# A change to a kernel

A Trainium2 kernel in raw Bass. Each change is traced through the code before it is run; then its result is given, and at the end why.

## The inputs

From the reference program:

~~~python
D_MODEL = 1024
BATCH = 1
SEQ = 512
DEPTH = 2
DEC_BATCH = 8
DEC_SEQ = 8
PAST_LEN = 4096
PAGE_SIZE = 128
N_META = 16
N_MIXERS = 2
SC_WIDTH = 3
CF_WIDTH = 31
D_SC = D_MODEL
D_CF = D_MODEL
N_GROUPS = 4
EXPERTS_PER_GROUP = 8
N_EXPERTS = N_GROUPS * EXPERTS_PER_GROUP
TOP_K = 2
D_EXPERT = D_MODEL // 4
ALPHA = float((2 * DEPTH) ** 0.25)
BETA = float((8 * DEPTH) ** -0.25)
N_A = (DEPTH + 1) // 2
N_B = DEPTH // 2
LN_EPS = 1e-5
kernel_name = "hybrid_shortconv_conformer_hmoe_step"
_drawn_inputs = setup_inputs
def setup_inputs(seed: int = 0) -> dict:
    key = jax.random.key(seed)
    ks = jax.random.split(key, 32)
    f32 = jnp.float32
    nrm = lambda k, shape, s: jax.random.normal(k, shape, f32) * s
    d, F = D_MODEL, D_EXPERT
    return {
        "x_prompt": nrm(ks[0], (BATCH, SEQ, d), 1.0),
        "x_sample": nrm(ks[1], (DEC_BATCH, DEC_SEQ, d), 1.0),
        "state_conv_a": nrm(ks[2], (N_A, DEC_BATCH, SC_WIDTH - 1, D_SC), 1.0),
        "state_conv_b": nrm(ks[3], (N_B, DEC_BATCH, CF_WIDTH - 1, D_CF), 1.0),
        "meta_tokens": nrm(ks[4], (N_META, d), 1.0),
        "sc_w_in": nrm(ks[5], (N_A, d, 3 * D_SC), d ** -0.5),
        "sc_conv_w": nrm(ks[6], (N_A, SC_WIDTH, D_SC), SC_WIDTH ** -0.5),
        "sc_w_out": nrm(ks[7], (N_A, D_SC, d), BETA * D_SC ** -0.5),
        "cf_w_pw1": nrm(ks[8], (N_B, d, 2 * D_CF), d ** -0.5),
        "cf_b_pw1": nrm(ks[9], (N_B, 2 * D_CF), 0.02),
        "cf_conv_w": nrm(ks[10], (N_B, CF_WIDTH, D_CF), CF_WIDTH ** -0.5),
        "cf_conv_b": nrm(ks[11], (N_B, D_CF), 0.02),
        "cf_ln_g": 1.0 + nrm(ks[12], (N_B, D_CF), 0.02),
        "cf_ln_b": nrm(ks[13], (N_B, D_CF), 0.02),
        "cf_w_pw2": nrm(ks[14], (N_B, D_CF, d), BETA * D_CF ** -0.5),
        "cf_b_pw2": nrm(ks[15], (N_B, d), 0.02),
        "ln1_g": 1.0 + nrm(ks[16], (DEPTH, d), 0.02),
        "ln1_b": nrm(ks[17], (DEPTH, d), 0.02),
        "ln2_g": 1.0 + nrm(ks[18], (DEPTH, d), 0.02),
        "ln2_b": nrm(ks[19], (DEPTH, d), 0.02),
        "rt_group_w": nrm(ks[20], (DEPTH, d, N_GROUPS), d ** -0.5),
        "rt_group_b": nrm(ks[21], (DEPTH, N_GROUPS), 0.01),
        "rt_expert_w": nrm(ks[22], (DEPTH, d, N_EXPERTS), d ** -0.5),
        "rt_expert_b": nrm(ks[23], (DEPTH, N_EXPERTS), 0.01),
        "moe_w_gate": nrm(ks[24], (DEPTH, N_EXPERTS, d, F), d ** -0.5),
        "moe_w_up": nrm(ks[25], (DEPTH, N_EXPERTS, d, F), d ** -0.5),
        "moe_w_down": nrm(ks[26], (DEPTH, N_EXPERTS, F, d), BETA * F ** -0.5),
    }
def setup_inputs(seed=0):
    import zlib
    import numpy as np
    out = dict(_drawn_inputs(seed))
    spreads = {}
    factors = {'cf_conv_b': 5.497,
     'cf_ln_g': 17.641,
     'cf_ln_b': 37.373,
     'cf_b_pw2': 16.217,
     'rt_group_b': 114.414,
     'rt_expert_b': 6.693}
    for name, (base, spread) in spreads.items():
        noise = np.random.default_rng([zlib.crc32(name.encode()), seed]).standard_normal(out[name].shape)
        drawn = base * np.exp(spread * noise) if base else spread * noise
        out[name] = __import__('jax').numpy.asarray(drawn.astype(out[name].dtype))
    for name, factor in factors.items():
        out[name] = (out[name] * factor).astype(out[name].dtype)
    return out
~~~

## The kernel

This version passes the check below. Parts that the changes do not touch are left out, as marked.

~~~python
from contextlib import ExitStack
import concourse.bass as bass
from concourse import mybir
# ... lines 4 to 9 stand in the diff
AX = mybir.AxisListType.X
P = 128
BANK = 512
ALPHA = 4.0 ** 0.25
LN_EPS = 1e-5
def build_decoder_step(nc, x_prompt, x_sample, state_a, state_b, meta, sc_w_in, sc_conv_w, sc_w_out,
# ... lines 16 to 18 left out
    _, SEQ, D = x_prompt.shape
    NS, DS, _ = x_sample.shape
    META = meta.shape[0]
    DEPTH, E, _, F = w_gate.shape
    G = rg_w.shape[2]
    EG = E // G
    KA, KB = sc_conv_w.shape[1], cf_conv_w.shape[1]
    HA, HB = KA - 1, KB - 1
    NP = META + SEQ
    T = NP + NS * DS
    NT = -(-T // P)
    ROWS = [min(P, T - t * P) for t in range(NT)]
    C = D // P
    HALF = T // 2
    PH = NP - HALF
    assert NP > HALF and NP - (NT - 1) * P == META and T % 2 == 0 and HALF <= BANK
    WA = HA + NP
    LA = WA + NS * (HA + DS)
    WB = HB + NP
    LB = WB + NS * (HB + DS)
    SA = HA + NS * HA
    SB = HB + NS * DS
    PAIRS = 2 * T
    XROWS = PAIRS + P
    TILES = (PAIRS - E) // P + E
# ... lines 44 to 50 stand in the diff
    with ExitStack() as ctx:
        def sb(name, shape, dt=F32):
            return ctx.enter_context(nc.sbuf_tensor(name, shape, dt))
        def sem(name):
            return ctx.enter_context(nc.semaphore(name))
        ps = ctx.enter_context(nc.psum_tensor("ps", [P, 8, BANK], F32))
        B_TURN, B_RANK, B_LOGIT = 6, 4, 5
# ... lines 58 to 70 stand in the diff
        rw = sb("rw", [P, DEPTH, C, G + E])
        rb = sb("rb", [P, DEPTH, G + E])
        ones16 = sb("ones16", [P, P], BF16)
        before16 = sb("before16", [P, P], BF16)
        pick16 = sb("pick16", [P, NT, E], BF16)
        ident = sb("ident", [P, P])
        ones = sb("ones", [P, P])
# ... lines 78 to 94 left out
        tab = sb("tab", [1, 3 * TAB + E + 1], I32)
# ... lines 96 to 98 left out
        u_in = [work[:, i * LA:(i + 1) * LA] for i in range(2)]
        c_sb = [work[:, 2 * LA + i * T:2 * LA + (i + 1) * T] for i in range(2)]
        acc_a = work[:, 2 * LA + 2 * T:2 * LA + 2 * T + LA - HA]
# ... lines 102 to 107 stand in the diff
        silu_sb = work[:, 3 * D:3 * D + F]
        hid = work[:, 3 * D + F:3 * D + 2 * F]
# ... lines 110 to 116 left out
        r_pos = work[:, 1024:1024 + 2 * NT * E].rearrange("p (i t e) -> p i t e", t=NT, e=E)
        vrows = work[0:NV, 0:P]
# ... lines 119 to 126 stand in the diff
        def bias_a(j): return cvec[:, KA * C + j:KA * C + j + 1]
        def bias_g(j): return cvec[:, KA * C + C + j:KA * C + C + j + 1]
        def conv_b(j): return cvec[:, KA * C + 2 * C + j:KA * C + 2 * C + j + 1]
        def cln_g(j): return cvec[:, KA * C + 3 * C + j:KA * C + 3 * C + j + 1]
        def cln_b(j): return cvec[:, KA * C + 4 * C + j:KA * C + 4 * C + j + 1]
        def cf_tap(k, j): return cvec[:, NV + k * C + j:NV + k * C + j + 1]
        h_turn = h[:].rearrange("p t (q k) -> p t k q", k=C)
        def seqs(ap, width):
            return ap.rearrange("p (s w) -> p s w", w=width)
        h_loaded = [sem(f"h_loaded{t}") for t in range(NT)]
        rows_loaded = sem("rows_loaded")
# ... lines 138 to 142 left out
        iota_made = sem("iota_made")
# ... lines 144 to 150 stand in the diff
        h_turned = sem("h_turned")
        hT_act, hT_dve = sem("hT_act"), sem("hT_dve")
        q_done = sem("q_done")
# ... lines 154 to 160 stand in the diff
        state_turned, state_act, state_out = sem("state_turned"), sem("state_act"), sem("state_out")
        proj_done, z_done = sem("proj_done"), sem("z_done")
        h_scaled = sem("h_scaled")
# ... lines 164 to 172 left out
        L = range(DEPTH)
# ... lines 174 to 182 left out
        y_done = [sem(f"y_done{l}") for l in L]
# ... lines 184 to 190 left out
        NWIN, NWOUT = C // WIN_BLOCKS, 2
        NPW, NPW2 = -(-C // PW_BLOCKS), 2
# ... lines 193 to 198 stand in the diff
        ring_gu = ring[:].rearrange("p (s u k c) -> p s u k c", s=SLOTS, u=3, k=C)
        ring_dn = ring[:].rearrange("p (s u k d) -> p s u k d", s=SLOTS, u=3, k=FK)
# ... lines 201 to 204 left out
        def _(sp):
            given = [0] * SLOTS
            def load_mixer(n, pieces):
                for dst, src in pieces:
                    sp.dma_start(dst, src).then_inc(slot_loaded[n % SLOTS], 16)
                    given[n % SLOTS] += 16
            def mixer_pieces(layer, i):
                n = SEQ_MIX[layer] + i
                s = slot(n)
                if layer == 0 and i < NWIN:
                    w = WIN_BLOCKS * P
                    v = s[:, 0:C * 3 * w].rearrange("p (k g c) -> p k g c", k=C, g=3)
                    src = sc_w_in[0].rearrange("(p k) (g c) -> p k g c", k=C, g=3)
# ... lines 218 to 228 left out
            def expert_pieces(layer, n, e):
                s = slot(n)
                u = C * F
                e1 = bass.ds(e, 1)
                return [(s[:, 0:u], w_gate[layer, e1].rearrange("e (p k) f -> p (e k f)", k=C)),
                        (s[:, u:2 * u], w_up[layer, e1].rearrange("e (p k) f -> p (e k f)", k=C)),
                        (s[:, 2 * u:3 * u], w_down[layer, e1].rearrange("e (p k) d -> p (e k d)", k=FK))]
            def pass_on(n):
                sp.wait_ge(slot_loaded[n % SLOTS], given[n % SLOTS])
                sp.sem_inc(weights_ready, 1)
            for layer in L:
                if layer > 0:
                    sp.wait_ge(tab_ready, layer)
                for i in range(MIX_SLOTS[layer] + SLOTS):
# ... lines 243 to 246 left out
                    if m >= 0:
                        if layer > 0 and m < SEQ_MIX[layer]:
                            e = m - SEQ_EXP[layer - 1]
                            upto = sp.value_load(tab[0:1, 2 * TAB + e:2 * TAB + e + 1], min_val=0, max_val=TILES)
                            sp.wait_ge(y_done[layer - 1], upto + 1)
                        else:
                            used = sum(MIX_SLOTS[:layer]) + m - SEQ_MIX[layer] + 1
                            sp.wait_ge(mixer_slots_used, used)
# ... lines 255 to 261 stand in the diff
                        load_mixer(n, expert_pieces(layer, n, i - MIX_SLOTS[layer]))
                sp.wait_ge(tab_ready, layer + 1)
                base = list(given)
                with sp.Fori(1, E // SLOTS) as g:
                    for r in range(SLOTS):
# ... lines 267 to 269 left out
                        sp.wait_ge(slot_loaded[behind], sofar)
                        sp.sem_inc(weights_ready, 1)
                        upto = sp.value_load(tab[0:1, bass.ds(g * SLOTS + (2 * TAB + r - SLOTS), 1)],
                                             min_val=0, max_val=TILES)
                        sp.wait_ge(y_done[layer], upto + 1)
                        for dst, src in expert_pieces(layer, n, g * SLOTS + r):
# ... lines 276 to 281 stand in the diff
                sp.wait_ge(ln_done, NT * (2 * DEPTH - 1) + t + 1)
# ... lines 283 to 285 left out
                sp.dma_start(y_prompt[0, r0:r0 + hi - lo, :], h[lo:hi, t, :]).then_inc(out_stored, 16)
                if t == NT - 1:
                    sp.dma_start(y_sample.rearrange("s t d -> (s t) d"), h[META:ROWS[t], t, :]).then_inc(out_stored, 16)
            sp.wait_ge(out_stored, 16 * (NT + 1))
        @block.scalar
        def _(act):
# ... lines 292 to 298 left out
            at = 0
            for v in (sc_conv_w[0].rearrange("k (j c) -> (k j) c", c=P),
# ... lines 301 to 304 left out
                n = v.shape[0]
# ... lines 306 to 315 stand in the diff
                act.dma_start(rw[:, l, :, G:G + E], re_w[l].rearrange("(p k) e -> p k e", k=C)).then_inc(router_loaded, 16)
                act.dma_start(rb[:, l, 0:G], rg_b[l].partition_broadcast(P)).then_inc(router_loaded, 16)
                act.dma_start(rb[:, l, G:G + E], re_b[l].partition_broadcast(P)).then_inc(router_loaded, 16)
            act.dma_start(new_b_sample[0, :, 0:HB - DS, :], state_b[0, :, DS:HB, :]).then_inc(state_out, 16)
# ... lines 320 to 324 left out
            act.wait_ge(zeros_made, 1)
            for l in L:
                act.dma_start(xs[l][PAIRS:XROWS, :], stage[:]).then_inc(pads_stored, 16)
# ... lines 328 to 335 stand in the diff
                t, n = m % NT, ROWS[m % NT]
                act.wait_ge(var_ready, m + 1)
                nc.scalar.activation(sd[0:n, t, 0:1], mv[0:n, t, 1:2], ACT.Sqrt, bias=eps[0:n, 0:1]).then_inc(sd_ready, 1)
# ... lines 339 to 341 left out
            def state_rows(layer, n):
                act.wait_ge(state_turned, layer + 1)
                if layer == 0:
                    act.wait_ge(pads_stored, 32)
                else:
                    act.wait_ge(h_scaled, NT * 2 * layer + NT)
                for i in range(2):
                    last = nc.scalar.copy(stage[0:n, i * DH:(i + 1) * DH], ps[0:n, 4 + i, :])
                last.then_inc(state_act, 1)
                act.wait_ge(state_act, layer + 1)
            def experts(l):
# ... lines 353 to 360 left out
                def copy_xT(s):
                    act.wait_ge(x_turned[l], s + 1)
                    src = ps[:, B_TURN, :].rearrange("p (k n) -> p k n", n=P)
# ... lines 364 to 401 left out
                act.sem_inc(ys_complete, 1)
            for t in range(NT):
                copy_hT(t)
            act.wait_ge(rows_turned, 1)
            nc.scalar.copy(cvec[:], ps[:, 0, 0:NV + KB * C])
# ... lines 407 to 413 stand in the diff
                pair = 2 * ((3 * j) % 4)
                nc.scalar.copy(c_sb[j % 2].rearrange("p (a n) -> p a n", a=2),
                               ps[:, pair:pair + 2, 0:HALF]).then_inc(c_copied, 1)
            state_rows(0, SA)
            act.dma_start(new_a_prompt[0, 0], stage[0:HA, :]).then_inc(state_out, 16)
            act.dma_start(new_a_sample[0].rearrange("s r d -> (s r) d"), stage[HA:SA, :]).then_inc(state_out, 16)
            for layer in L:
# ... lines 421 to 444 left out
                if layer == DEPTH - 1:
# ... lines 446 to 471 stand in the diff
                for j in range(C):
# ... lines 473 to 477 left out
        def _(pool):
            done = [0]
# ... lines 480 to 492 left out
            for dst, base in ((iota_e, 0), (iota_s, 0), (iota_m, -64)):
# ... lines 494 to 499 stand in the diff
                    for t in range(NT):
# ... lines 501 to 517 stand in the diff
                    for c in range(2):
# ... lines 519 to 533 left out
        def _(pe):
            pe.wait_ge(consts_made, 3)
            pe.wait_ge(zeros_made, 1)
            def turn_h(m):
                t, n = m % NT, ROWS[m % NT]
                if m >= 1:
                    pe.wait_ge(hT_act, m)
                    pe.wait_ge(hT_dve, m)
                for k in range(C):
# ... lines 543 to 558 stand in the diff
                if t >= 2:
                    pe.wait_ge(z_done, 2 * NT * layer + 2 * (t - 1))
                for half in range(2):
                    w = slot(n0 + half)[:, 0:C * DH].rearrange("p (j n) -> p j n", j=C)
                    pe.wait_ge(weights_ready, n0 + half + 1)
# ... lines 564 to 567 left out
            def route(layer, t):
                n = ROWS[t]
                m = NT * (2 * layer + 1) + t
                pe.wait_ge(hT_act, m + 1)
# ... lines 572 to 578 stand in the diff
                for t in range(NT + 1):
                    if t < NT:
                        project(layer, t)
                    if t == NT - 1:
                        pe.wait_ge(proj_done, 2 * NT * (layer + 1))
                        pe.sem_inc(mixer_slots_used, 2)
# ... lines 585 to 656 left out
                down(last, False)
# ... lines 658 to 691 stand in the diff
            last.then_inc(state_turned, 1)
            pe.wait_ge(a_mixed, C)
# ... lines 694 to 699 left out
            pe.wait_ge(hT_act, 3 * NT)
            pe.wait_ge(hT_dve, 3 * NT)
# ... lines 702 to 726 stand in the diff
            last.then_inc(state_turned, 1)
            for j in range(C):
                if j == 0:
# ... lines 730 to 738 stand in the diff
            experts(1)
        @block.vector
        def _(dve):
            done = [0]
            def step(ins):
                done[0] += 1
                ins.then_inc(step_s, 1)
                dve.wait_ge(step_s, done[0])
# ... lines 747 to 750 left out
            nc.vector.memset(scan[:], 0.0)
# ... lines 752 to 760 stand in the diff
                    ins = nc.vector.bn_stats(bn[0:n, t, i, :], h[0:n, t, i * DH:(i + 1) * DH])
                step(ins)
                nc.vector.bn_aggr(mv[0:n, t, :], bn[0:n, t].rearrange("p a b -> p (a b)")).then_inc(var_ready, 1)
            def ln_rstd(m):
# ... lines 765 to 767 left out
                nc.vector.tensor_scalar(sd[0:n, t, 2:3], mv[0:n, t, 0:1], sd[0:n, t, 1:2], -1.0, ALU.mult,
                                        ALU.mult).then_inc(rstd_ready, 1)
# ... lines 770 to 933 left out
            def combine(layer):
# ... lines 935 to 956 left out
                if layer == 0:
                    copy_hT(3 * NT - 2)
# ... lines 959 to 977 stand in the diff
                dve.wait_ge(q_done, 3 * j + 2)
                nc.vector.tensor_tensor(u[:, HA:HA + HALF], ps[:, pair, 0:HALF], c[:, 0:HALF], ALU.mult)
                nc.vector.tensor_tensor(u[:, HA + HALF:WA], ps[:, pair + 1, 0:PH], c[:, HALF:NP], ALU.mult)
                ins = nc.vector.tensor_tensor(seqs(u[:, WA:LA], HA + DS)[:, :, HA:HA + DS],
# ... lines 982 to 987 stand in the diff
                    step(nc.vector.scalar_tensor_tensor(out=acc_a, in0=u[:, k:k + w], scalar=sc_tap(k, j), in1=acc_a,
                                                        op0=ALU.mult, op1=ALU.add))
                dve.wait_ge(q_done, 3 * j + 3)
                pair = 2 * ((3 * j + 2) % 4)
# ... lines 992 to 997 left out
                ins.then_inc(a_mixed, 1)
# ... lines 999 to 1002 left out
            dve.wait_ge(y_stored[0], (last_tile(dve) + 1) * 32)
# ... lines 1004 to 1014 stand in the diff
                        (u[:, HB:HB + HALF], ps[:, pair, 0:HALF], sg[:, 0:HALF]),
                        (u[:, HB + HALF:WB], ps[:, pair + 1, 0:PH], sg[:, HALF:NP]),
                        (seqs(u[:, WB:LB], HB + DS)[:, :, HB:HB + DS], seqs(ps[:, pair + 1, PH:HALF], DS),
                         seqs(sg[:, NP:T], DS))):
                    ins = nc.vector.scalar_tensor_tensor(out=out, in0=in0, scalar=bias_a(j), in1=in1,
# ... lines 1020 to 1040 stand in the diff
            ins.then_inc(mean_ready, 1)
            dve.wait_ge(mean_ready, 1)
            for j in range(C):
                nc.vector.tensor_tensor(mixT[:, j, :], mixT[:, j, :], mean_sb, ALU.subtract).then_inc(centred, 1)
            dve.wait_ge(csd_ready, 1)
            step(nc.vector.reciprocal(mean_sb, rstd_sb))
            dve.wait_ge(squared, C)
            for j in range(C):
                nc.vector.tensor_tensor(mixT[:, j, :], mixT[:, j, :], mean_sb, ALU.mult).then_inc(normed, 1)
# ... lines 1050 to 1057 left out
def kernel(**inputs):
# ... lines 1059 to 1064 left out
    for name in _INS:
        a = _np.ascontiguousarray(inputs[name])
        arrays[f"in_{name}_dram"] = a
        args.append(nc.dram_tensor(f"in_{name}_dram", a.shape, _mybir.dt.from_np(a.dtype), kind="ExternalInput").ap())
# ... lines 1069 to 1071 left out
    for i, shape in enumerate(outs):
        args.append(nc.dram_tensor(f"out_{i}_dram", shape, _mybir.dt.float32, kind="ExternalOutput").ap())
# ... lines 1074 to 1076 left out
~~~

## The check

Each version is built for the chip and then run in the instruction-level simulator with its race detector on. The run must end, and the outputs must be finite and agree with the reference within bounds. A version can fail by a data race, a semaphore race, a deadlock, NaN or inf, wrong values, a read of memory that it has not written, or a refusal by the build. The simulator fills memory that was never written with NaN and refuses most reads of bytes that still belong to an earlier tile.

## Change 1, to the kernel above

~~~diff
--- before.py
+++ after.py
@@ -4,6 +4,7 @@
 ALU = mybir.AluOpType
 ACT = mybir.ActivationFunctionType
 F32 = mybir.dt.float32
+F32R = mybir.dt.float32r
 I32 = mybir.dt.int32
 U32 = mybir.dt.uint32
 BF16 = mybir.dt.bfloat16
@@ -44,7 +45,7 @@
     TAB = 48
     assert TAB >= TILES + 2 and PAIRS > 2 * P
     SLOT = 3 * C * F
-    SLOTS = 4
+    SLOTS = 3
     WIN_BLOCKS = 2
     PW_BLOCKS = 3
     DH = D // 2
@@ -58,13 +59,18 @@
         B_GU, B_HIDT, B_Y = 0, 1, 2
         ring = sb("ring", [P, SLOTS * SLOT])
         h = sb("h", [P, NT, D])
-        hT = sb("hT", [P, C, T])
+        hT_hi = sb("hT_hi", [P, C, T], F32R)
+        hT_lo = sb("hT_lo", [P, C, T], F32R)
+        KC = C // 2
+        w_hi = sb("w_hi", [P, 2, KC, P], F32R)
+        w_lo = sb("w_lo", [P, 2, KC, P], F32R)
+        DIAGS = 8
+        diag = sb("diag", [P, DIAGS, P])
         mixT = sb("mixT", [P, C, T])
         work = sb("work", [P, 4640])
         stage = sb("stage", [P, D])
         lnp = sb("lnp", [P, 2, D])
         hist_a = sb("hist_a", [P, C, NS * HA])
-        hist_b = sb("hist_b", [P, C, NS * HB])
         keep = sb("keep", [P, C, SB])
         NV = KA * C + 2 * C + 3 * C
         cvec = sb("cvec", [P, NV + KB * C])
@@ -102,6 +108,16 @@
         glu = [work[:, i * LB:(i + 1) * LB] for i in range(4)]
         sig = [work[:, 4 * LB + i * T:4 * LB + (i + 1) * T] for i in range(2)]
         mean_sb, rstd_sb = sig
+        squares = [work[:, i * T:(i + 1) * T] for i in range(4)]
+        PE_CONVS = (1, 4)
+        DVE_CONVS = [j for j in range(C) if j not in PE_CONVS]
+        glu_of = {j: glu[i % 2] for i, j in enumerate(DVE_CONVS)} | {j: glu[2 + i] for i, j in enumerate(PE_CONVS)}
+        CUT = 20
+        PLAN_B = [("P", 0), ("P", 1), ("P", 2), ("P", 3), ("C", 1, 0, CUT), ("P", 4), ("P", 5), ("C", 1, CUT, KB),
+                  ("P", 6), ("P", 7), ("C", 4, 0, KB)]
+        assert C == 8
+        NHB = NS * HB // 2
+        hb_rows = work[0:NHB, 2 * LB:2 * LB + D]
         x_rows = work[:, 0:D]
         xT = work[:, D:2 * D].rearrange("p (k n) -> p k n", n=P)
         y_rows = work[:, 2 * D:3 * D]
@@ -119,8 +135,6 @@
         KBR = KB * C // 2
         cfrows = [work[0:KBR, P * (1 + i):P * (2 + i)] for i in range(2)]
         harows = work[0:NS * HA, 3 * P:3 * P + D]
-        NHB = NS * HB // 2
-        hbrows = [work[0:NHB, 3 * P + D * (1 + i):3 * P + D * (2 + i)] for i in range(2)]
         xs = [nc.dram_tensor(f"x_sorted{l}", (XROWS, D), F32).ap() for l in range(DEPTH)]
         ys = [nc.dram_tensor(f"y_sorted{l}", (XROWS, D), F32).ap() for l in range(DEPTH)]
         def sc_tap(k, j): return cvec[:, k * C + j:k * C + j + 1]
@@ -144,7 +158,11 @@
         zeros_made = sem("zeros_made")
         rows_turned = sem("rows_turned")
         rows_act = sem("rows_act")
-        rows_dve = sem("rows_dve")
+        w_hi_ready, w_lo_ready, w_used = sem("w_hi_ready"), sem("w_lo_ready"), sem("w_used")
+        diag_ready, diag_used = sem("diag_ready"), sem("diag_used")
+        pe_conv_done, pe_conv_read = sem("pe_conv_done"), sem("pe_conv_read")
+        hist_loaded, hist_turned, hist_read = sem("hist_loaded"), sem("hist_turned"), sem("hist_read")
+        squares_used = sem("squares_used")
         slot_loaded = [sem(f"slot_loaded{i}") for i in range(SLOTS)]
         weights_ready = sem("weights_ready")
         mixer_slots_used = sem("mixer_slots_used")
@@ -154,7 +172,7 @@
         c_copied, cv_done, a_mixed = sem("c_copied"), sem("cv_done"), sem("a_mixed")
         kept = sem("kept")
         g_done = sem("g_done")
-        sig_done, glu_done, hist_put = sem("sig_done"), sem("glu_done"), sem("hist_put")
+        sig_done, glu_done, b_step = sem("sig_done"), sem("glu_done"), sem("b_step")
         conv_step, conv_done = sem("conv_step"), sem("conv_done")
         sums_done, mean_ready, centred, squared = sem("sums_done"), sem("mean_ready"), sem("centred"), sem("squared")
         vars_done, csd_ready, normed, b_mixed = sem("vars_done"), sem("csd_ready"), sem("normed"), sem("b_mixed")
@@ -193,6 +211,24 @@
         MIX_SLOTS = [NWIN + NWOUT, NPW + NPW2]
         SEQ_MIX = [0, MIX_SLOTS[0] + E]
         SEQ_EXP = [MIX_SLOTS[0], MIX_SLOTS[0] + E + MIX_SLOTS[1]]
+        class Product:
+            def __init__(self, index, n, col, pitch, frees):
+                self.index, self.n, self.col, self.pitch, self.frees = index, n, col, pitch, frees
+        def products(layer):
+            out = []
+            for j in range(C):
+                per = WIN_BLOCKS if layer == 0 else PW_BLOCKS
+                nb = min(per, C - j // per * per)
+                groups = 3 if layer == 0 else 2
+                for r in range(groups):
+                    out.append(Product(groups * j + r, SEQ_MIX[layer] + j // per, (r * nb + j % per) * P,
+                                       groups * nb * P, r == groups - 1 and j % per == nb - 1))
+            return out
+        PRODUCTS = [products(0), products(1)]
+        SPLITS = [0, 2 * len(PRODUCTS[0])]
+        def raw_chunk(p, c):
+            w = ring[:, (p.n % SLOTS) * SLOT:(p.n % SLOTS) * SLOT + C * p.pitch].rearrange("p (k c) -> p k c", k=C)
+            return w[:, c * KC:(c + 1) * KC, p.col:p.col + P]
         LAG = 2
         def slot(n):
             return ring[:, (n % SLOTS) * SLOT:(n % SLOTS + 1) * SLOT]
@@ -255,7 +291,7 @@
                     if n == 1:
                         for t in range(NT):
                             sp.wait_ge(h_loaded[t], 16 if 0 < t < NT - 1 else 32)
-                        sp.wait_ge(rows_loaded, 16 * 10)
+                        sp.wait_ge(rows_loaded, 16 * 8)
                     if i < MIX_SLOTS[layer]:
                         load_mixer(n, mixer_pieces(layer, i))
                     else:
@@ -276,6 +312,12 @@
                             sp.dma_start(dst, src).then_inc(slot_loaded[n % SLOTS], 16)
                 for r in range(SLOTS):
                     given[r] = base[r] + 48 * (E // SLOTS - 1)
+                for e in range(E // SLOTS * SLOTS, E):
+                    n = SEQ_EXP[layer] + e
+                    pass_on(n - LAG)
+                    upto = sp.value_load(tab[0:1, 2 * TAB + e - SLOTS:2 * TAB + e - SLOTS + 1], min_val=0, max_val=TILES)
+                    sp.wait_ge(y_done[layer], upto + 1)
+                    load_mixer(n, expert_pieces(layer, n, e))
             for i in range(LAG):
                 pass_on(SEQ_EXP[-1] + E - LAG + i)
             for t in range(NT):
@@ -306,10 +348,9 @@
                 act.dma_start(vrows[at:at + n, :], v).then_inc(rows_loaded, 16)
                 at += n
             taps = cf_conv_w[0].rearrange("k (j c) -> (k j) c", c=P)
-            hb = state_b[0].rearrange("s r d -> (s r) d")
+            hb_dram = state_b[0].rearrange("s r d -> (s r) d")
             for i in range(2):
                 act.dma_start(cfrows[i], taps[i * KBR:(i + 1) * KBR, :]).then_inc(rows_loaded, 16)
-                act.dma_start(hbrows[i], hb[i * NHB:(i + 1) * NHB, :]).then_inc(rows_loaded, 16)
             act.dma_start(harows, state_a[0].rearrange("s r d -> (s r) d")).then_inc(rows_loaded, 16)
             for l in L:
                 act.dma_start(rw[:, l, :, 0:G], rg_w[l].rearrange("(p k) g -> p k g", k=C)).then_inc(router_loaded, 16)
@@ -328,8 +369,20 @@
             def copy_hT(m):
                 t, n = m % NT, ROWS[m % NT]
                 act.wait_ge(h_turned, m + 1)
-                src = ps[:, B_TURN, :].rearrange("p (k n) -> p k n", n=P)[:, :, 0:n]
-                nc.scalar.copy(hT[:, 0:C // 2, t * P:t * P + n], src).then_inc(hT_act, 1)
+                for i in range(1 if m // NT % 2 else 2):
+                    src = ps[:, B_TURN + i, :].rearrange("p (k n) -> p k n", n=P)[:, :, 0:n]
+                    if m // NT % 2:
+                        last = nc.scalar.copy(xT[:, 0:KC, 0:n], src)
+                    else:
+                        last = nc.scalar.copy(hT_hi[:, i * KC:(i + 1) * KC, t * P:t * P + n], src)
+                last.then_inc(hT_act, 1)
+            def split_hi(layer, p):
+                act.wait_ge(weights_ready, p.n + 1)
+                for c in range(2):
+                    i = SPLITS[layer] + 2 * p.index + c
+                    if i >= 2:
+                        act.wait_ge(w_used, i - 1)
+                    nc.scalar.copy(w_hi[:, i % 2], raw_chunk(p, c)).then_inc(w_hi_ready, 1)
             def scale_h(t, signal):
                 nc.scalar.mul(h[0:ROWS[t], t, :], h[0:ROWS[t], t, :], ALPHA).then_inc(signal, 1)
             def normalise(m):
@@ -407,7 +460,11 @@
             nc.scalar.copy(hist_a[:].rearrange("p c n -> p (c n)"), ps[:, 1, 0:C * NS * HA]).then_inc(rows_act, 1)
             for t in range(NT):
                 scale_h(t, h_scaled)
-            for j in range(C):
+            for p in PRODUCTS[0]:
+                split_hi(0, p)
+                if p.index % 3 != 1:
+                    continue
+                j = p.index // 3
                 act.wait_ge(q_done, 3 * j + 1)
                 if j >= 2:
                     act.wait_ge(cv_done, j - 1)
@@ -446,26 +503,57 @@
                     continue
                 act.wait_ge(ln_done, (i + 2) * NT)
                 load_ln_params(i + 2)
-                for j in range(C):
-                    if j >= 4:
-                        act.wait_ge(conv_done, j - 3)
-                        act.wait_ge(kept, C + j - 3)
-                    else:
-                        act.wait_ge(zeros_made, 2)
-                    dst = seqs(glu[j % 4][:, WB:LB], HB + DS)[:, :, 0:HB]
-                    nc.scalar.copy(dst, hist_b[:, j, :].rearrange("p (s r) -> p s r", r=HB)).then_inc(hist_put, 1)
+                def load_history(i):
+                    act.dma_start(hb_rows, hb_dram[i * NHB:(i + 1) * NHB, :]).then_inc(hist_loaded, 16)
+                def read_history(i):
+                    act.wait_ge(hist_turned, i + 1)
+                    for b in range(2):
+                        last = nc.scalar.copy(mixT[:, 4 * b:4 * b + 4, i * NHB:(i + 1) * NHB],
+                                              ps[:, 6 + b, 0:4 * NHB].rearrange("p (j n) -> p j n", n=NHB))
+                    last.then_inc(hist_read, 1)
+                def sigmoid(j):
                     act.wait_ge(g_done, 2 * j + 1)
                     if j >= 2:
                         act.wait_ge(glu_done, j - 1)
                     pair = 2 * ((2 * j) % 3)
                     nc.scalar.activation(sig[j % 2].rearrange("p (a n) -> p a n", a=2), ps[:, pair:pair + 2, 0:HALF],
                                          ACT.Sigmoid, bias=bias_g(j)).then_inc(sig_done, 1)
+                def read_conv(i):
+                    j = PE_CONVS[i]
+                    act.wait_ge(pe_conv_done, i + 1)
+                    nc.scalar.activation(mixT[:, j, :].rearrange("p (a n) -> p a n", a=2), ps[:, 6:8, 0:HALF],
+                                         ACT.Identity, bias=conv_b(j)).then_inc(pe_conv_read, 1)
+                load_history(0)
+                unread = []
+                convs_ended = 0
+                for what in PLAN_B:
+                    if what[0] == "C":
+                        if what[3] == KB:
+                            unread.append(convs_ended)
+                            convs_ended += 1
+                        continue
+                    j = what[1]
+                    split_hi(1, PRODUCTS[1][2 * j])
+                    if j == 1:
+                        read_history(1)
+                    for i in unread:
+                        read_conv(i)
+                    unread = []
+                    split_hi(1, PRODUCTS[1][2 * j + 1])
+                    if j == 0:
+                        read_history(0)
+                        load_history(1)
+                    sigmoid(j)
+                for i in unread:
+                    read_conv(i)
                 state_rows(1, SB)
                 act.dma_start(new_b_prompt[0, 0], stage[0:HB, :]).then_inc(state_out, 16)
                 act.dma_start(new_b_sample[0, :, HB - DS:HB, :], stage[HB:SB, :]).then_inc(state_out, 16)
                 for j in range(C):
                     act.wait_ge(centred, j + 1)
-                    nc.scalar.activation(hT[:, j, :], mixT[:, j, :], ACT.Square).then_inc(squared, 1)
+                    if j >= 4:
+                        act.wait_ge(squares_used, j - 3)
+                    nc.scalar.activation(squares[j % 4], mixT[:, j, :], ACT.Square).then_inc(squared, 1)
                 act.wait_ge(vars_done, 1)
                 nc.scalar.activation(rstd_sb.rearrange("p (a n) -> p a n", a=2), ps[:, 6:8, 0:HALF], ACT.Sqrt,
                                      bias=eps[:, 0:1], scale=1.0 / D).then_inc(csd_ready, 1)
@@ -494,6 +582,15 @@
                 n = dst.shape[1]
                 step(nc.gpsimd.iota(dst[:].bitcast(I32), pattern=[[1, n]], base=base, channel_multiplier=0))
                 nc.gpsimd.tensor_copy(dst[:], dst[:].bitcast(I32)).then_inc(iota_made, 1)
+            def split_lo(layer, p):
+                for c in range(2):
+                    i = SPLITS[layer] + 2 * p.index + c
+                    pool.wait_ge(w_hi_ready, i + 1)
+                    nc.gpsimd.tensor_tensor(w_lo[:, i % 2], raw_chunk(p, c), w_hi[:, i % 2].bitcast(F32),
+                                            ALU.subtract).then_inc(w_lo_ready, 1)
+                if p.frees:
+                    pool.wait_ge(w_lo_ready, i + 1)
+                    pool.sem_inc(mixer_slots_used, 1)
             for layer in L:
                 if layer == 1:
                     pool.wait_ge(b2_loaded, 16)
@@ -501,17 +598,22 @@
                         n = ROWS[t]
                         pool.wait_ge(h_mul, t + 1)
                         nc.gpsimd.tensor_tensor(h[0:n, t, :], h[0:n, t, :], stage[0:n, :], ALU.add).then_inc(h_scaled, 1)
-                for j in range(C):
-                    if layer == 0:
-                        pool.wait_ge(cv_done, j + 1)
-                        nc.gpsimd.tensor_copy(keep[:, j, 0:HA], u_in[j % 2][:, NP:WA])
-                        nc.gpsimd.tensor_copy(keep[:, j, HA:SA].rearrange("p (s r) -> p s r", r=HA),
-                                              seqs(u_in[j % 2][:, WA:LA], HA + DS)[:, :, DS:DS + HA]).then_inc(kept, 1)
-                    else:
-                        pool.wait_ge(glu_done, j + 1)
-                        nc.gpsimd.tensor_copy(keep[:, j, 0:HB], glu[j % 4][:, NP:WB])
-                        nc.gpsimd.tensor_copy(keep[:, j, HB:SB].rearrange("p (s r) -> p s r", r=DS),
-                                              seqs(glu[j % 4][:, WB:LB], HB + DS)[:, :, HB:HB + DS]).then_inc(kept, 1)
+                if layer == 0:
+                    for p in PRODUCTS[0]:
+                        split_lo(0, p)
+                else:
+                    made = 0
+                    for what in PLAN_B:
+                        if what[0] == "P":
+                            split_lo(1, PRODUCTS[1][2 * what[1]])
+                            split_lo(1, PRODUCTS[1][2 * what[1] + 1])
+                            continue
+                        for k in range(what[2], what[3]):
+                            if made >= DIAGS:
+                                pool.wait_ge(diag_used, made - DIAGS + 1)
+                            nc.gpsimd.tensor_scalar(diag[:, made % DIAGS, :], ident[:], cf_tap(k, what[1]), None,
+                                                    ALU.mult).then_inc(diag_ready, 1)
+                            made += 1
                 pool.wait_ge(pos_ready, layer + 1)
                 for t in range(NT):
                     n = ROWS[t]
@@ -543,16 +645,24 @@
                     last = nc.tensor.transpose(ps[:, B_TURN + k // 4, (k % 4) * P:(k % 4) * P + n],
                                                h_turn[0:n, t, k, :], ident[0:n, 0:n])
                 last.then_inc(h_turned, 1)
-            def product_T(n_slot, col, pitch, pair, done, release):
-                w = slot(n_slot)[:, 0:C * pitch].rearrange("p (k c) -> p k c", k=C)
-                for k in range(C):
-                    for a in range(2):
-                        last = nc.tensor.matmul(ps[:, pair + a, 0:HALF], w[:, k, col:col + P],
-                                                hT[:, k, a * HALF:(a + 1) * HALF], start=(k == 0), stop=(k == C - 1))
+            def product_T(layer, p, pair, done):
+                for c in range(2):
+                    i = SPLITS[layer] + 2 * p.index + c
+                    pe.wait_ge(w_hi_ready, i + 1)
+                    pe.wait_ge(w_lo_ready, i + 1)
+                    for kc in range(KC):
+                        k = c * KC + kc
+                        for w, x in ((w_hi, hT_hi), (w_hi, hT_lo), (w_lo, hT_hi)):
+                            for a in range(2):
+                                last = nc.tensor.matmul(ps[:, pair + a, 0:HALF], w[:, i % 2, kc, :],
+                                                        x[:, k, a * HALF:(a + 1) * HALF],
+                                                        start=(k == 0 and w is w_hi and x is hT_hi),
+                                                        stop=(k == C - 1 and w is w_lo))
+                    if c == 0:
+                        last.then_inc(w_used, 1)
                 last.then_inc(done, 1)
-                if release:
-                    pe.wait_ge(done, release)
-                    pe.sem_inc(mixer_slots_used, 1)
+                pe.wait_ge(done, p.index + 1)
+                pe.sem_inc(w_used, 1)
             def project(layer, t):
                 n = ROWS[t]
                 n0 = SEQ_MIX[layer] + MIX_SLOTS[layer] - 2
@@ -572,7 +682,7 @@
                 pe.wait_ge(hT_dve, m + 1)
                 w = G + E
                 for k in range(C):
-                    last = nc.tensor.matmul(ps[0:n, B_LOGIT, t * w:(t + 1) * w], hT[:, k, t * P:t * P + n],
+                    last = nc.tensor.matmul(ps[0:n, B_LOGIT, t * w:(t + 1) * w], xT[:, k, 0:n],
                                             rw[:, layer, k, :], start=(k == 0), stop=(k == C - 1))
                 last.then_inc(logits_done, 1)
             def mixer_tail(layer):
@@ -658,34 +768,22 @@
             for t in range(NT):
                 pe.wait_ge(h_loaded[t], 16 if 0 < t < NT - 1 else 32)
                 turn_h(t)
-            pe.wait_ge(rows_loaded, 16 * 10)
+            pe.wait_ge(rows_loaded, 16 * 8)
             nc.tensor.transpose(ps[:, 0, 0:NV], vrows, ident[0:NV, 0:NV])
             for i in range(2):
                 nc.tensor.transpose(ps[:, 0, NV + i * KBR:NV + (i + 1) * KBR], cfrows[i], ident[0:KBR, 0:KBR])
             for j in range(C):
                 n = NS * HA
-                nc.tensor.transpose(ps[:, 1, j * n:(j + 1) * n], harows[:, j * P:(j + 1) * P], ident[0:n, 0:n])
-            for j in range(C):
-                for i in range(2):
-                    c0 = (j % 2) * 2 * NHB + i * NHB
-                    last = nc.tensor.transpose(ps[:, 2 + j // 2, c0:c0 + NHB], hbrows[i][:, j * P:(j + 1) * P],
-                                               ident[0:NHB, 0:NHB])
+                last = nc.tensor.transpose(ps[:, 1, j * n:(j + 1) * n], harows[:, j * P:(j + 1) * P], ident[0:n, 0:n])
             last.then_inc(rows_turned, 1)
             pe.wait_ge(rows_act, 1)
-            pe.wait_ge(rows_dve, 1)
             pe.wait_ge(hT_act, NT)
             pe.wait_ge(hT_dve, NT)
-            for j in range(C):
-                n = SEQ_MIX[0] + j // WIN_BLOCKS
-                pe.wait_ge(weights_ready, n + 1)
-                for r in range(3):
-                    q = 3 * j + r
-                    if q >= 4:
-                        pe.wait_ge((a_mixed, c_copied, cv_done)[r], j - 1 if r == 0 else j)
-                    w = WIN_BLOCKS * P
-                    last_of_slot = r == 2 and j % WIN_BLOCKS == WIN_BLOCKS - 1
-                    product_T(n, r * w + (j % WIN_BLOCKS) * P, 3 * w, 2 * (q % 4), q_done,
-                              q + 1 if last_of_slot else 0)
+            for p in PRODUCTS[0]:
+                j, r = p.index // 3, p.index % 3
+                if p.index >= 4:
+                    pe.wait_ge((a_mixed, c_copied, cv_done)[r], j - 1 if r == 0 else j)
+                product_T(0, p, 2 * (p.index % 4), q_done)
             pe.wait_ge(kept, C)
             for j in range(C):
                 last = nc.tensor.transpose(ps[0:SA, 4 + j // 4, (j % 4) * P:(j % 4 + 1) * P], keep[:, j, 0:SA], ident[:])
@@ -702,25 +800,61 @@
             tiles = last_tile(pe) + 1
             pe.wait_ge(y_dve[0], tiles)
             pe.wait_ge(y_act[0], tiles)
-            for j in range(C):
-                i = j // PW_BLOCKS
-                nb = min(PW_BLOCKS, C - i * PW_BLOCKS)
-                n = SEQ_MIX[1] + i
-                pe.wait_ge(weights_ready, n + 1)
+            def turn_history(i):
+                pe.wait_ge(hist_loaded, 16 * (i + 1))
+                if i:
+                    pe.wait_ge(hist_read, i)
+                for j in range(C):
+                    last = nc.tensor.transpose(ps[:, 6 + j // 4, (j % 4) * NHB:(j % 4 + 1) * NHB],
+                                               hb_rows[:, j * P:(j + 1) * P], ident[0:NHB, 0:NHB])
+                last.then_inc(hist_turned, 1)
+            def conv_taps(i, j, k0, k1, used):
+                if k0 == 0:
+                    pe.wait_ge(glu_done, j + 1)
+                    pe.wait_ge(b_step, 2 * j + 2)
+                    pe.wait_ge(hist_read, 2)
+                    if i:
+                        pe.wait_ge(pe_conv_read, i)
+                u = glu_of[j]
+                for k in range(k0, k1):
+                    pe.wait_ge(diag_ready, used + 1)
+                    d = diag[:, used % DIAGS, :]
+                    ends = dict(start=(k == 0), stop=(k == KB - 1))
+                    nc.tensor.matmul(ps[:, 6, 0:HALF], d, u[:, k:k + HALF], **ends)
+                    nc.tensor.matmul(ps[:, 7, 0:PH], d, u[:, k + HALF:k + NP], skip_group_check=True, **ends)
+                    last = nc.tensor.matmul(seqs(ps[:, 7, PH:HALF], DS), d,
+                                            seqs(u[:, WB:LB], HB + DS)[:, :, k:k + DS],
+                                            start=False, stop=(k == KB - 1), skip_group_check=True)
+                    last.then_inc(diag_used, 1)
+                    used += 1
+                if k1 == KB:
+                    pe.wait_ge(diag_used, used)
+                    pe.sem_inc(pe_conv_done, 1)
+                return used
+            used = convs = 0
+            for what in PLAN_B:
+                j = what[1]
+                if what[0] == "C":
+                    used = conv_taps(convs, j, what[2], what[3], used)
+                    convs += what[3] == KB
+                    continue
                 for r in range(2):
-                    q = 2 * j + r
-                    if q >= 3:
+                    p = PRODUCTS[1][2 * j + r]
+                    if p.index >= 3:
                         pe.wait_ge((glu_done, sig_done)[r], j - 1 if r == 0 else j)
-                    last_of_slot = r == 1 and (j % PW_BLOCKS == nb - 1)
-                    product_T(n, (r * nb + j % PW_BLOCKS) * P, 2 * nb * P, 2 * (q % 3), g_done,
-                              q + 1 if last_of_slot else 0)
-            for j in range(C):
-                pe.wait_ge(conv_done, j + 1)
+                    product_T(1, p, 2 * (p.index % 3), g_done)
+                    if j == 0:
+                        turn_history(r)
+            pe.wait_ge(pe_conv_read, len(PE_CONVS))
+            order = DVE_CONVS[:-2] + list(PE_CONVS) + DVE_CONVS[-2:]
+            for j in order:
+                if j in DVE_CONVS:
+                    pe.wait_ge(conv_done, DVE_CONVS.index(j) + 1)
                 for a in range(2):
                     last = nc.tensor.matmul(ps[:, 6 + a, 0:HALF], ones[:], mixT[:, j, a * HALF:(a + 1) * HALF],
-                                            start=(j == 0), stop=(j == C - 1))
+                                            start=(j == order[0]), stop=(j == order[-1]))
             last.then_inc(sums_done, 1)
-            pe.wait_ge(kept, 2 * C)
+            pe.wait_ge(b_step, 2 * C)
             pe.wait_ge(sig_done, C)
             for j in range(C):
                 last = nc.tensor.transpose(ps[0:SB, 4 + j // 4, (j % 4) * P:(j % 4 + 1) * P], keep[:, j, 0:SB], ident[:])
@@ -730,9 +864,11 @@
                     pe.wait_ge(mean_ready, 1)
                 pe.wait_ge(squared, j + 1)
                 for a in range(2):
-                    last = nc.tensor.matmul(ps[:, 6 + a, 0:HALF], ones[:], hT[:, j, a * HALF:(a + 1) * HALF],
+                    last = nc.tensor.matmul(ps[:, 6 + a, 0:HALF], ones[:], squares[j % 4][:, a * HALF:(a + 1) * HALF],
                                             start=(j == 0), stop=(j == C - 1))
-            last.then_inc(vars_done, 1)
+                last.then_inc(squares_used, 1)
+            pe.wait_ge(squares_used, C)
+            pe.sem_inc(vars_done, 1)
             pe.wait_ge(b_mixed, C)
             mixer_tail(1)
             rank(1)
@@ -752,9 +888,17 @@
             nc.vector.memset(stage[:], 0.0).then_inc(zeros_made, 1)
             def copy_hT(m):
                 t, n = m % NT, ROWS[m % NT]
-                dve.wait_ge(h_turned, m + 1)
-                src = ps[:, B_TURN + 1, :].rearrange("p (k n) -> p k n", n=P)[:, :, 0:n]
-                nc.vector.tensor_copy(hT[:, C // 2:C, t * P:t * P + n], src).then_inc(hT_dve, 1)
+                if m // NT % 2:
+                    dve.wait_ge(h_turned, m + 1)
+                    src = ps[:, B_TURN + 1, :].rearrange("p (k n) -> p k n", n=P)[:, :, 0:n]
+                    nc.vector.tensor_copy(xT[:, KC:C, 0:n], src).then_inc(hT_dve, 1)
+                    return
+                dve.wait_ge(hT_act, m + 1)
+                for i in range(2):
+                    src = ps[:, B_TURN + i, :].rearrange("p (k n) -> p k n", n=P)[:, :, 0:n]
+                    at = (slice(None), slice(i * KC, (i + 1) * KC), slice(t * P, t * P + n))
+                    last = nc.vector.tensor_tensor(hT_lo[at], src, hT_hi[at].bitcast(F32), ALU.subtract)
+                last.then_inc(hT_dve, 1)
             def ln_stats(m):
                 t, n = m % NT, ROWS[m % NT]
                 for i in range(2):
@@ -959,19 +1103,11 @@
                     copy_hT(3 * NT - 1)
             for t in range(NT):
                 copy_hT(t)
-            dve.wait_ge(rows_turned, 1)
-            for i in range(C // 2):
-                last = nc.vector.tensor_copy(hist_b[:, 2 * i:2 * i + 2, :].rearrange("p c n -> p (c n)"),
-                                             ps[:, 2 + i, 0:4 * NHB])
-            last.then_inc(rows_dve, 1)
             dve.wait_ge(rows_act, 1)
-            dve.wait_ge(rows_dve, 1)
             for i in range(2):
                 step(nc.vector.memset(u_in[i][:, 0:HA], 0.0))
             for j in range(C):
                 u, c, pair = u_in[j % 2], c_sb[j % 2], 2 * ((3 * j + 1) % 4)
-                if j >= 2:
-                    dve.wait_ge(kept, j - 1)
                 nc.vector.tensor_copy(seqs(u[:, WA:LA], HA + DS)[:, :, 0:HA],
                                       hist_a[:, j, :].rearrange("p (s r) -> p s r", r=HA))
                 dve.wait_ge(c_copied, j + 1)
@@ -982,6 +1118,9 @@
                                               seqs(ps[:, pair + 1, PH:HALF], DS), seqs(c[:, NP:T], DS), ALU.mult)
                 ins.then_inc(cv_done, 1)
                 dve.wait_ge(cv_done, j + 1)
+                nc.vector.tensor_copy(keep[:, j, 0:HA], u[:, NP:WA])
+                nc.vector.tensor_copy(keep[:, j, HA:SA].rearrange("p (s r) -> p s r", r=HA),
+                                      seqs(u[:, WA:LA], HA + DS)[:, :, DS:DS + HA]).then_inc(kept, 1)
                 w = LA - HA
                 step(nc.vector.tensor_scalar(acc_a, u[:, 0:w], sc_tap(0, j), None, ALU.mult))
                 for k in range(1, KA):
@@ -1004,11 +1143,9 @@
             for i in range(4):
                 ins = nc.vector.memset(glu[i][:, 0:HB], 0.0)
             ins.then_inc(zeros_made, 1)
-            taken = [0]
-            for j in range(C):
-                u, sg, pair = glu[j % 4], sig[j % 2], 2 * ((2 * j + 1) % 3)
-                if j >= 4:
-                    dve.wait_ge(kept, C + j - 3)
+            taken = 0
+            def gate(j):
+                u, sg, pair = glu_of[j], sig[j % 2], 2 * ((2 * j + 1) % 3)
                 dve.wait_ge(sig_done, j + 1)
                 dve.wait_ge(g_done, 2 * j + 2)
                 for out, in0, in1 in (
@@ -1020,21 +1157,32 @@
                                                          op0=ALU.add, op1=ALU.mult)
                 ins.then_inc(glu_done, 1)
                 dve.wait_ge(glu_done, j + 1)
-                dve.wait_ge(hist_put, j + 1)
-                m = mixT[:, j, :]
+                dve.wait_ge(hist_read, 2)
+                nc.vector.tensor_copy(seqs(u[:, WB:LB], HB + DS)[:, :, 0:HB],
+                                      seqs(mixT[:, j, 0:NS * HB], HB)).then_inc(b_step, 1)
+                nc.vector.tensor_copy(keep[:, j, 0:HB], u[:, NP:WB])
+                nc.vector.tensor_copy(keep[:, j, HB:SB].rearrange("p (s r) -> p s r", r=DS),
+                                      seqs(u[:, WB:LB], HB + DS)[:, :, HB:HB + DS]).then_inc(b_step, 1)
+                dve.wait_ge(b_step, 2 * j + 2)
+            for j in range(C):
+                gate(j)
+                if j in PE_CONVS:
+                    continue
+                u, m = glu_of[j], mixT[:, j, :]
                 for k in range(KB):
                     for out, src in ((m[:, 0:NP], u[:, k:k + NP]),
                                      (seqs(m[:, NP:T], DS), seqs(u[:, WB:LB], HB + DS)[:, :, k:k + DS])):
                         if k == 0:
                             ins = nc.vector.tensor_scalar(out, src, cf_tap(k, j), conv_b(j), ALU.mult, ALU.add)
                         else:
-                            dve.wait_ge(conv_step, taken[0] - 1)
+                            dve.wait_ge(conv_step, taken - 1)
                             ins = nc.vector.scalar_tensor_tensor(out=out, in0=src, scalar=cf_tap(k, j), in1=out,
                                                                  op0=ALU.mult, op1=ALU.add)
                         ins.then_inc(conv_step, 1)
-                        taken[0] += 1
-                dve.wait_ge(conv_step, taken[0])
+                        taken += 1
+                dve.wait_ge(conv_step, taken)
                 dve.sem_inc(conv_done, 1)
+            dve.wait_ge(pe_conv_read, len(PE_CONVS))
             dve.wait_ge(sums_done, 1)
             ins = nc.vector.tensor_scalar(mean_sb.rearrange("p (a n) -> p a n", a=2), ps[:, 6:8, 0:HALF], 1.0 / D, None,
                                           ALU.mult)
~~~

### Trace

1. The diff, hunk by hunk.
- F32R is added. SLOTS goes from 4 to 3.
- `hT` becomes `hT_hi`/`hT_lo`. `w_hi`, `w_lo` and `diag` are new, and `hist_b` goes.
- `squares`, `PE_CONVS`, `glu_of`, `PLAN_B` and `hb_rows` appear, with `squares` and `hb_rows` being views of `work`. `hbrows` goes.
- Semaphores: `rows_dve` and `hist_put` go; `w_*`, `diag_*`, `pe_conv_*`, `hist_*`, `squares_used` and `b_step` come.
- SP: `rows_loaded` is waited at 128, and a tail loop loads the last experts.
- ACT: splits weights, loads history by DMA and reads it back from PSUM by copies, evacuates the PE convolutions, and squares into `squares`.
- Pool: makes `w_lo` and `diag`, frees mixer slots, and no longer copies `keep`.
- PE: three-term products, history transposes and two convolutions in banks 6 and 7.
- DVE: makes `hT_lo`, copies `keep`, and runs six convolutions.

2. Space. T = 592, so each `hT` half is 8*592*4 = 18944 bytes. The ring loses 24576, `hist_b` loses 7680, the second `hT` adds 18944, `w_hi` and `w_lo` add 8192, `diag` adds 4096. The net is -1024 bytes, so nothing grows.

3. Expert tail with three slots. E // SLOTS = 10, so the loop covers g = 1..9, experts 3..29, and the new tail covers 30 and 31. `given[r] = base[r] + 48 * 9` is the count after expert 29. The tail's `pass_on(n - LAG)` passes 28, then 29, each the newest load in its slot, and the closing loop passes 30 and 31. Agrees. The lines defining `behind` and `sofar` are left out.

4. Mixer slots. `frees` is true four times in layer 0 (per = 2) and three times in layer 1 (blocks 3, 3, 2). With PE's two per layer the totals are 6 and 11, as `used` expects. Pool frees raw weights after `w_lo_ready`, and `w_lo` is computed after `w_hi_ready`, so both readers of the ring are finished. Could SP stall at n = 7, which waits for used = 5, before slot 5 is passed? That depends on `pass_on` preceding the wait, and those lines are left out; the tail loop places them in that order.

5. `w_hi`/`w_lo` buffers. Chunk i uses i % 2. ACT waits `w_used >= i - 1` before chunk i, meaning chunk i-2 is consumed. PE increments at c == 0 by the matmul and at c == 1 after waiting `done`. Pool overwrites `w_lo[i % 2]` only after `w_hi_ready >= i + 1`, hence also after that use. Closed. Index 0 of layer 1 is SPLITS[1] = 48, continuing the count.

6. PSUM in the PE convolution. PH = 528 - 296 = 232. At k = 0 bank 7 gets a `start=True` matmul in 0:232, clearing the bank's bits; the next, `start=False` in 232:296, finds clear bits and overwrites. The Trainium skill's PSUM page states this behaviour. Later taps add. Products between the two pieces of convolution 1 use banks 0 to 5. Sound.

7. `diag`: Pool waits `diag_used >= made - 7` before reusing slot made % 8, and PE increments once per tap after the third matmul; matmuls complete in program order. Sound.

8. History rows. Who else owns these bytes? WB = 30 + 528 = 558 and LB = 558 + 8*38 = 862.
- `glu[2]` is work[1724:2586] and `glu[3]` is work[2586:3448].
- `hb_rows = work[0:NHB, 2 * LB:2 * LB + D]` is partitions 0..119, columns 1724:2748.
- So it covers `glu[2][:, 0:30]` (1724:1754) and `glu[3][:, 0:30]` (2586:2616).
DVE still writes those pads once: `for i in range(4): ins = nc.vector.memset(glu[i][:, 0:HB], 0.0)`, with `ins.then_inc(zeros_made, 1)`.

9. Is the history DMA ordered against that memset? `load_history(0)` is issued by ACT after `act.wait_ge(ln_done, (i + 2) * NT)` and `load_ln_params`. The removed block held `act.wait_ge(zeros_made, 2)`, and no printed new line replaces it. The memset follows, in DVE's order, `dve.wait_ge(y_stored[0], ...)`, hence after `combine(0)` with its `copy_hT(3 * NT - 1)`. That copy itself waits for ACT's `hT_act`, so the edge runs from ACT to DVE and not back. An `ln_done` count is needed before those transposes, so it cannot stand for the later memset.

10. Could the chain through PE supply the edge? PE's `turn_history(0)` waits `hist_loaded` 16, and the product before it waits `w_hi_ready` and `w_lo_ready`; layer entry waits `hT_dve` 3*NT, again before the memset. `load_history(1)` follows ACT's `hist_turned` 1, also without a DVE edge. The first DVE event of the layer that ACT awaits is `glu_done`, at j = 2. So both DMAs, and the transposes reading `hb_rows`, are unordered with the DVE memset of columns 1724:1754 and 2586:2616.

11. Does the value survive a lucky order? If the memset lands first, the second DMA leaves history in the causal pads of `glu[2]` and `glu[3]` on partitions 0..119. Gate 1 and gate 4 write only from HB on, and no later memset is printed, so the `u[:, k:k + HALF]` matmuls for k < 30 read history for the first outputs. If the memset lands after a DMA, it spoils history rows. No order gives correct bytes.

12. Remaining places.
- `gate(1)` writes `glu[2]` from HB after `sig_done` 2, and ACT's `sigmoid(1)` follows `read_history(1)`; the rest of `hb_rows` is therefore free by then. Closed.
- History parked in `mixT[:, j, 0:240]` is copied by gate j before DVE convolution j, under `b_step`, and for PE convolutions `conv_taps` waits `b_step` before `read_conv` overwrites it.
- `squares` overlap `glu`, but `centred` follows DVE's `pe_conv_read` wait. Closed.
- `xT` for routing is single-buffered; the order of `turn_h` and `route` is left out.

13. Weighing. The overlap of `hb_rows` with the zero pads is certain from printed constants, and the removed `zeros_made` wait leaves DMA against memset unordered on every schedule, which is met at the opening of layer 1. The corrupted pads would produce wrong values later, in the convolutions. The forecast is a data race on `work`, with wrong values as the follower.

Verdict before the run: it fails with a data race (chance of passing: 5 in 100).

### Result

The version failed with a data race.

~~~text
RaceCondition: Single-core race (core 0)
WRITE(work) without proper synchronization with prior op WRITE(work) that updates hist_loaded to 16, but this WRITE only waited on hist_loaded >= 0. The prior op is SDMA packets on HWDGE queue of Activation (qActDynamicHW) engines 0,1,2,3,4,5,6,7,8,9,10,11,12,13,14 (#105 on engine 0).
Prior Instruction I-1170 : ACT DMACopy out=[dt.float32@work_set+1724:[[4640, 120], [1, 1024]]] in=[dt.float32@in_state_conv_b_dram_set:[[1024, 120], [1, 1024]]] queue=qActDynamicHW mode=Copy oob_is_err=True cce_op=AluOpType.bypass single_packet=False ant_dge_precooked=True  update:S[hist_loaded]+=16
Current Instruction I-6882 : DVE Memset out=[dt.float32@work_set+1724:[[4640, 128], [1, 30]]] mode=Const constant=0 
~~~

## Trying a fix

Steps 8 to 10 found this. The prior WRITE is `load_history(0)` into `work` from column 1724, 120 partitions; the current one is DVE's memset of `glu[2][:, 0:HB]`. Both `hb_rows` loads and their transposes must finish before the pads are zeroed; `hist_turned` at 2 proves that.

~~~diff
--- before.py
+++ after.py
@@ -1141,4 +1141,5 @@
             combine(0)
             dve.wait_ge(y_stored[0], (last_tile(dve) + 1) * 32)
+            dve.wait_ge(hist_turned, 2)
             for i in range(4):
                 ins = nc.vector.memset(glu[i][:, 0:HB], 0.0)
~~~

`hist_turned` reaches 2 after PE has waited for `hist_loaded` 32 and read both loads, so both pads are zeroed last, before any convolution reads them. No cycle is visible: the second turn needs products 0 and 1 and `hist_read` 1, none waiting on a layer 1 gate, and `gate(0)` already waits for `hist_read` 2. Left-out code and later convolutions, never reached in the failed run, may hide another fault. Chance of passing: 77 in 100.

The patched version passed the check.

The run confirms the cure: the memset now follows both loads and both history transposes, and no deadlock appeared. The patched version was not run on a chip. The whole change is kept. The wait also holds back the pads of `glu[0]` and `glu[1]`, which `hb_rows` does not touch, and the gating in `gate(0)`, which before had to wait for the second history load only after its products. That overlap is given up.

## Why change 1 failed

The rule is that a DMA's write and another engine's write to the same bytes need a wait, or a chain of waits, between them, and here only one direction gives correct data: the pads have to be zeroed after the last history row has been read. The Trainium skill's DMA page says the ordering an author has is the completion semaphore, and no wait in the failing version used it, directly or through PE, against the memset.

Before the change, `hbrows` were turned into `hist_b` at the start of the kernel, so no history load shared the opening of layer 1 with the pads, and ACT's copies into `glu` came after `act.wait_ge(zeros_made, 2)`.

A chip could be harmed too. Unless the memset happens to fall after both history transposes, either it spoils history rows, or a later load leaves history in the causal pads, which the taps need to be zeros. No run showed wrong values, since the failing run stopped at the race.

The trace in hindsight. The forecast of a data race was right, and steps 8 to 10 decided it. Step 11's "No order gives correct bytes" is false: a memset after the second load completes and after PE's second history transpose has read the rows, but before the pads are first read, gives correct history and zero pads. For the same reason its sentence "If the memset lands after a DMA, it spoils history rows" is too broad: rows that PE has already read are no longer needed. Nothing enforced that order in the failing version; the patched version does. Steps 3, 4 and 12 left unseen lines open around `behind`, `pass_on` and `turn_h`; the failing run stopped at its first race and did not settle them for layer 1, but the patched version leaves that code unchanged and passed the check.

To carry over. When a scratch view is placed over a buffer that another engine initialises, compute both column ranges. Where they overlap and the initial values are needed later, find the waits that put the initialisation after the load and its last reader, especially if the change deletes a wait on the initialiser's semaphore.
